# A change to a kernel

A Trainium2 kernel in Tile. Each change is traced through the code before it is run; then its result is given, and at the end why.

## The inputs

From the reference program:

~~~python
D_MODEL = 1024
BATCH = 1
SEQ = 1024
DEPTH = 1
PLE_DIM = 256
RMS_EPS = 1e-6
RWKV_HEADS = 8
RWKV_HEAD_DIM = 64
RWKV_WIDTH = RWKV_HEADS * RWKV_HEAD_DIM
DECAY_LORA = 64
AAA_LORA = 64
GATE_LORA = 128
GN_EPS = 64e-5
RWKV_COLS = 3 * RWKV_WIDTH + DECAY_LORA + AAA_LORA + GATE_LORA
DIFF_HEADS = 4
DIFF_HEAD_DIM = 64
DIFF_QK_WIDTH = DIFF_HEADS * 2 * DIFF_HEAD_DIM
DIFF_V_DIM = 2 * DIFF_HEAD_DIM
DIFF_V_WIDTH = DIFF_HEADS * DIFF_V_DIM
DIFF_COLS = 2 * DIFF_QK_WIDTH + DIFF_V_WIDTH
ROPE_THETA = 10000.0
Q_BLOCK = 128
GATE_COLS = 2 * D_MODEL
IN_COLS = RWKV_COLS + DIFF_COLS + GATE_COLS
N_GROUPS = 4
EXPERTS_PER_GROUP = 8
N_EXPERTS = N_GROUPS * EXPERTS_PER_GROUP
TOP_K = 2
EXPERT_FF = 512
ROW_BLOCK = 128
kernel_name = 'hybrid_rwkv7_diffattn_hmoe_block'
~~~

The reference program's inputs, by name, type and shape:

~~~text
x: float32 [1, 1024, 1024]
p: float32 [1, 1, 1024, 256]
norm_mix: float32 [1, 1024]
w_in: float32 [1, 1024, 5376]
rwkv_mu: float32 [1, 1792]
rwkv_w0: float32 [1, 512]
rwkv_w2: float32 [1, 64, 512]
rwkv_a0: float32 [1, 512]
rwkv_a2: float32 [1, 64, 512]
rwkv_g2: float32 [1, 128, 512]
rwkv_k_k: float32 [1, 512]
rwkv_k_a: float32 [1, 512]
rwkv_r_k: float32 [1, 8, 64]
rwkv_ln_w: float32 [1, 512]
rwkv_ln_b: float32 [1, 512]
q_norm: float32 [1, 64]
k_norm: float32 [1, 64]
lambda_q1: float32 [1, 64]
lambda_k1: float32 [1, 64]
lambda_q2: float32 [1, 64]
lambda_k2: float32 [1, 64]
subln_w: float32 [1, 128]
w_branch_rwkv: float32 [1, 512, 1024]
w_branch_diff: float32 [1, 512, 1024]
w_out: float32 [1, 1024, 1024]
norm_ffn: float32 [1, 1024]
w_group: float32 [1, 1024, 4]
b_group: float32 [1, 4]
w_expert_router: float32 [1, 1024, 32]
b_expert_router: float32 [1, 32]
w_gate: float32 [1, 32, 1024, 512]
w_up: float32 [1, 32, 1024, 512]
w_down: float32 [1, 32, 512, 1024]
norm_ple: float32 [1, 1024]
w_ple_gate: float32 [1, 1024, 1024]
w_ple_proj: float32 [1, 256, 1024]
~~~

## The kernel

This version passes the check below. Parts that the changes do not touch are left out, as marked.

~~~python
import math
from contextlib import ExitStack
from itertools import chain
import concourse.bass as bass
import concourse.tile as tile
from concourse import mybir
import concourse._compat as _compat
def _warn_once_fixed(msg, *args, **kwargs):
    pass
_compat.warn_once_per_call_stack = _warn_once_fixed
_compat.log.warn_once_per_call_stack = _warn_once_fixed
try:
    bass.log.warn_once_per_call_stack = _warn_once_fixed
except Exception:
    pass
F32 = mybir.dt.float32
F32R = mybir.dt.float32r
I32 = mybir.dt.int32
AF = mybir.ActivationFunctionType
OP = mybir.AluOpType
AX = mybir.AxisListType
PSUM = bass.MemoryType.PSUM
DRAM = bass.MemoryType.DRAM
S = 1024
D = 1024
NT = S // 128
KT = D // 128
W = 512
RC = 1792
DC = 1536
NH = 8
EPS = 1e-6
GN_EPS = 64e-5
NEG = -3.0e38
C0 = math.exp(-0.5)
LAM_INIT = 0.8 - 0.6
NE = 32
FF = 512
def bcast_rows(ap, n, parts=128, off=0):
    return bass.AP(tensor=ap.tensor, offset=ap.offset + off, ap=[[0, parts], [1, n]])
class Kern:
    def __init__(self, ctx, tc, A, out, dbg=None):
        self.ctx, self.tc, self.nc, self.A, self.out = ctx, tc, tc.nc, A, out
        self.dbg = dbg or {}
        self.pcv = 3
        self.atn, self.w1gap, self.w1n, self.fln = 2.6, 4, 1.5, 0.6
    def pool(self, name, bufs=1, space=None, ctx=None, side="left"):
        kw = {"reuse_waits": "tile", "side": side} if space is None else {"space": space}
        return (ctx or self.ctx).enter_context(self.tc.tile_pool(name=name, bufs=bufs, **kw))
    def mm3(self, ps, lh, ll, rh, rl, start, stop):
        mm = self.nc.tensor.matmul
        mm(ps, lh, rh, start=start, stop=False)
        mm(ps, lh, rl, start=False, stop=False)
        mm(ps, ll, rh, start=False, stop=stop)
    def split(self, hi, lo, src, scale=None):
        nc = self.nc
        if scale is None:
            nc.scalar.activation(hi, src, AF.Copy)
            nc.vector.tensor_tensor(lo, src, hi.bitcast(F32), op=OP.subtract)
        else:
            nc.scalar.activation(hi, src, AF.Copy, scale=scale)
            nc.vector.scalar_tensor_tensor(lo, src, scale, hi.bitcast(F32), op0=OP.mult, op1=OP.subtract)
    def rsqrt(self, pool, x, n, tag):
        nc = self.nc
        y = pool.tile([128, n], F32, name=tag + "y", tag=tag + "y")
        t = pool.tile([128, n], F32, name=tag + "t", tag=tag + "t")
        yi, xi = y.bitcast(I32), x.bitcast(I32)
        nc.vector.tensor_scalar(yi, xi, 1, None, op0=OP.arith_shift_right)
        nc.vector.tensor_scalar(yi, yi, -1.0, float(0x5F3759DF), op0=OP.mult, op1=OP.add)
        for _ in range(3):
            nc.vector.tensor_mul(t, y, y)
            nc.vector.scalar_tensor_tensor(t, t, -0.5, x, op0=OP.mult, op1=OP.mult)
            nc.vector.scalar_tensor_tensor(y, t, 1.5, y, op0=OP.add, op1=OP.mult)
        return y
    def consts(self):
        nc, A = self.nc, self.A
        cp = self.pool("consts")
        self.cp = cp
        jp = cp.tile([128, 128], F32, name="jp")
        nc.gpsimd.iota(jp, pattern=[[1, 128]], base=0, channel_multiplier=-1,
                       allow_small_or_imprecise_dtypes=True)
        self.jp = jp
        ident = cp.tile([128, 128], F32, name="ident")
        nc.vector.tensor_scalar(ident, jp, 0.0, None, op0=OP.is_equal)
        self.ident = ident
        self.mask = cp.tile([128, 512], F32, name="gmask")
        for b in range(4):
            nc.vector.tensor_scalar(self.mask[:, b * 128:(b + 1) * 128], jp, 0.0, None,
                                    op0=OP.is_ge if b % 2 else OP.is_gt)
    def wkv_consts(self, cp):
        nc, A = self.nc, self.A
        jp = self.jp
        pidx = cp.tile([128, 1], F32, name="pidx")
        nc.gpsimd.iota(pidx, pattern=[[0, 1]], base=0, channel_multiplier=1,
                       allow_small_or_imprecise_dtypes=True)
        self.ht = cp.tile([128, 2], F32, name="ht")
        nc.vector.tensor_scalar(self.ht[:, 0:1], pidx, 64.0, -C0, op0=OP.is_ge, op1=OP.mult)
        nc.vector.tensor_scalar(self.ht[:, 1:2], pidx, 64.0, -C0, op0=OP.is_lt, op1=OP.mult)
        self.tmat = cp.tile([128, 128], F32, name="tmat")
        nc.vector.tensor_scalar(self.tmat, self.mask[:, 128:256], -C0, None, op0=OP.mult)
        nc.vector.tensor_scalar(self.tmat, self.tmat, self.ht[:, 1:2], None, op0=OP.subtract)
        self.mu = cp.tile([128, RC], F32, name="mu")
        nc.sync.dma_start(self.mu, bcast_rows(A["rwkv_mu"], RC))
        self.wa0 = cp.tile([128, 2 * W], F32, name="wa0")
# ... lines 105 to 107 left out
        self.wa2 = cp.tile([128, W], F32, name="wa2")
        nc.sync.dma_start(self.wa2[:64], A["rwkv_w2"][0])
        nc.sync.dma_start(self.wa2[64:], A["rwkv_a2"][0])
        self.g2 = cp.tile([128, W], F32, name="g2")
        nc.sync.dma_start(self.g2, A["rwkv_g2"][0])
    def wkv_rows(self, cp, names):
        for nm in names:
            t = cp.tile([128, W], F32, name=nm)
            self.nc.sync.dma_start(t, bcast_rows(self.A["rwkv_" + nm], W))
            setattr(self, nm, t)
    def stage_a(self, q, mid):
        nc, A = self.nc, self.A
        nm = q.tile([128, D], F32, name="nmix")
        xs = []
        ss = q.tile([128, NT], F32, name="xss")
        sq = q.tile([128, D], F32, name="xsq")
        for t in range(NT):
            x = q.tile([128, D], F32, name=f"xt{t}")
            nc.sync.dma_start(x, A["x"][0, t * 128:(t + 1) * 128, :])
            xs.append(x)
            if t == 3:
                nc.sync.dma_start(nm, bcast_rows(A["norm_mix"], D))
                mid()
        for g in range(2):
            gs = slice(4 * g, 4 * g + 4)
            for t in range(4 * g, 4 * g + 4):
                nc.scalar.activation(sq, xs[t], AF.Square, accum_out=ss[:, t:t + 1])
# ... lines 135 to 140 left out
    def transpose_split(self, src, hi, lo, n, off):
        nc = self.nc
        for b in range(0, n, 4):
            ps = self.ps.tile([128, 4, 128], F32, name="tp", tag="sb"[b // 4], bufs=3)
            for i in range(4):
                nc.tensor.transpose(ps[:, i, :], src[:, (b + i) * 128:(b + i + 1) * 128], self.ident)
            self.split(hi[:, b:b + 4, off:off + 128], lo[:, b:b + 4, off:off + 128], ps)
    def load_w(self, src, c0, n):
        nc = self.nc
        hi = self.wp.tile([128, KT, 256], F32R, name="whi", bufs=2)
        lo = self.wp.tile([128, KT, 256], F32R, name="wlo", bufs=2)
        for b in range(2):
            raw = self.wp.tile([128, KT // 2, 256], F32, name="wraw", bufs=1)
            ks = slice(4 * b, 4 * b + 4)
            nc.sync.dma_start(raw, src[b * 512:(b + 1) * 512, c0:c0 + n].rearrange("(k p) n -> p k n", p=128))
            self.split(hi[:, ks], lo[:, ks], raw)
        return hi, lo
    def inproj_tok(self, w, dst, row0, dcol):
        nc = self.nc
        hi, lo = w
        for t2 in range(NT // 2):
            ps = self.ps.tile([128, 2, 256], F32, name="pj", tag="a", bufs=2)
# ... lines 163 to 169 left out
            ev = self.wp.tile([128, 2, 256], F32, name="pjev", bufs=2)
# ... lines 171 to 174 left out
    def rwkv_setup(self):
        nc = self.nc
        q = self.wk
        self.ln_w = q.tile([128, W], F32, name="ln_w")
        nc.sync.dma_start(self.ln_w, bcast_rows(self.A["rwkv_ln_w"], W))
        self.Sb = []
        for i in range(2):
            s = q.tile([128, 4, 128], F32, name=f"S{i}", tag=f"S{i}", bufs=1)
            nc.gpsimd.memset(s, 0.0)
            self.Sb.append(s)
        self.Xd, self.XdT = [], []
        for i in range(2):
            if i == 0:
                a = q.tile([128, NH, 128], F32, name=f"Xd{i}", tag=f"Xd{i}", bufs=1)
                nc.gpsimd.memset(a, 0.0)
                self.Xd.append(a)
            b = q.tile([128, NH, 128], F32, name=f"XT{i}", tag=f"XT{i}", bufs=1)
            nc.gpsimd.memset(b, 0.0)
            self.XdT.append(b)
    def rwkv_prep(self, c):
        nc, q = self.nc, self.wq
        T = lambda n, shape, bufs=1: q.tile(shape, F32, name=n, tag=n, bufs=bufs)
        R = lambda n: q.tile([128, W], F32, name=n, tag="row", bufs=self.rowb)
        P = T(f"P{c % 2}", [128, RC], 1)
        nc.sync.dma_start(P, self.prd[c * 128 + 1:c * 128 + 129, :])
        Q = T("Q", [128, RC], 1)
# ... lines 201 to 211 left out
        pl = self.ps.tile([128, 512], F32, name="pl", tag="b", bufs=3)
# ... lines 213 to 218 left out
        for i in range(2):
            pu = self.ps.tile([128, W], F32, name="pu", tag="s", bufs=3)
# ... lines 221 to 226 left out
        pg = self.ps.tile([128, W], F32, name="pg", tag="s", bufs=3)
# ... lines 228 to 231 left out
        pc = self.ps.tile([128, W], F32, name="pc", tag="s", bufs=3)
# ... lines 233 to 240 left out
        pt = self.ps.tile([128, 4, 2], F32, name="pt", tag="s", bufs=3)
# ... lines 242 to 259 left out
        be = R("be")
        ka = R("ka")
        nc.gpsimd.tensor_tensor(be, kk, a, op=OP.mult)
# ... lines 263 to 277 left out
        AR = T("AR", [128, 4, 2, 128])
        BK = T("BK", [128, 4, 2, 128])
        n = 0
        for dst, srcs in ((AR, (al, rh)), (BK, (be, ka))):
            for half in range(2):
                ps = self.ps.tile([128, 2, 2, 128], F32, name="ptr", tag="b", bufs=3)
                for pp in range(2):
                    pr = 2 * half + pp
                    for i in range(2):
                        nc.tensor.transpose(ps[:, pp, i, :], srcs[i][:, pr * 128:(pr + 1) * 128], self.ident)
                if n % 2 == 0:
                    nc.scalar.activation(dst[:, 2 * half:2 * half + 2], ps, AF.Copy)
                else:
                    nc.vector.tensor_copy(dst[:, 2 * half:2 * half + 2], ps)
                n += 1
        yield
        LT = T("LT", [128, NH, 128])
        for hb in range(2):
            ps = self.ps.tile([128, 4, 128], F32, name="pLT", tag="b", bufs=3)
# ... lines 297 to 301 left out
        for b in range(4):
            sl = slice(32 * b, 32 * b + 32)
            nc.sync.dma_start(self.ld[c, :, b].rearrange("h s t -> s h t"), LT[sl, :, sl])
        nc.scalar.dma_start(self.sp["LT"][c], LT)
        for nm, t in (("AR", AR), ("BK", BK)):
            nc.scalar.dma_start(self.sp[nm][c], t)
        for nm, t in (("be", be), ("ka", ka), ("v", v), ("vb", vb), ("g", g)):
            nc.scalar.dma_start(self.sp["rows"][c, :, self.spi[nm]], t)
    def rwkv_gram(self, c, R):
        nc, q = self.nc, self.wk
        T = lambda n, shape, bufs=1: q.tile(shape, F32, name=n, tag=n, bufs=bufs)
        AR = T("AR", [128, 4, 2, 128], 2)
        BK = T("BK", [128, 4, 2, 128], 1)
        nc.sync.dma_start(BK, self.sp["BK"][c])
        nc.sync.dma_start(AR, self.sp["AR"][c])
        rw = T("rows", [128, 3, W], 2)
        nc.sync.dma_start(rw, self.sp["rows"][c, :, :3])
        rw2 = T("rows2", [128, 2, W])
        nc.sync.dma_start(rw2, self.sp["rows"][c, :, 3:])
        XT = T("LT", [128, NH, 128], 1)
        nc.sync.dma_start(XT, self.sp["LT"][c])
        G = T("G", [128, NH, 3, 128], self.gb)
        R.update({nm: rw[:, i] if i < 3 else rw2[:, i - 3] for nm, i in self.spi.items()})
        R.update(AR=AR, G=G, LT=XT)
        yield
        for h in range(NH):
# ... lines 328 to 330 left out
            ps = self.ps.tile([128, 3, 128], F32, name="pG", tag="s", bufs=3)
# ... lines 332 to 336 left out
    def rwkv_inv(self, c4, q, tag, bufs):
        nc = self.nc
        T = lambda n, shape, bufs=1: q.tile(shape, F32, name=n, tag=n, bufs=bufs)
        cs = slice(4 * c4, 4 * c4 + 4)
        big = lambda: T(tag, [128, 2, W], bufs).rearrange("p a n -> p (a n)").rearrange("p (i j) -> p i j", i=32)
        L = big()
        nc.sync.dma_start(L, self.ld[cs].rearrange("c h b s t -> (c h b) s t"))
        X = big()
# ... lines 345 to 358 left out
    def rwkv_levels(self, c, R):
        nc, q = self.nc, self.wk
        T = lambda n, shape, bufs=1: q.tile(shape, F32, name=n, tag=n, bufs=bufs)
        LT = R["LT"]
        Xd, XT = self.Xd[0], self.XdT[c % 2]
        for b in range(4):
            sl = slice(32 * b, 32 * b + 32)
            nc.sync.dma_start(Xd[sl, :, sl], self.xd[c, :, b].rearrange("h i j -> i h j"))
            nc.vector.transpose(XT[sl, :, sl], Xd[sl, :, sl])
        yield
        mm = nc.tensor.matmul
        Q = T("Q32", [128, NH, 32])
        ps = self.ps.tile([128, NH, 32], F32, name="pQ", tag="s", bufs=3)
# ... lines 372 to 378 left out
        ps = self.ps.tile([128, 2, NH, 32], F32, name="pQ2", tag="s", bufs=3)
# ... lines 380 to 389 left out
        Q = T("Q64", [128, NH, 64])
        ps = self.ps.tile([128, NH, 64], F32, name="pQ3", tag="s", bufs=3)
# ... lines 392 to 396 left out
        ps = self.ps.tile([128, NH, 64], F32, name="pQ4", tag="s", bufs=3)
# ... lines 398 to 402 left out
    def rwkv_step(self, c, R):
        nc, q = self.nc, self.wk
        T = lambda n, shape, bufs=1: q.tile(shape, F32, name=n, tag=n, bufs=bufs)
        G, AR, v, be, ka = R["G"], R["AR"], R["v"], R["be"], R["ka"]
        XT = self.XdT[c % 2]
        So, Sn = self.Sb[c % 2], self.Sb[(c + 1) % 2]
        mm = nc.tensor.matmul
        ps = self.ps.tile([128, W], F32, name="pR", tag="b", bufs=3)
# ... lines 411 to 419 left out
        ps = self.ps.tile([128, W], F32, name="pS", tag="b", bufs=3)
# ... lines 421 to 425 left out
        if c < NT - 1:
            ps = self.ps.tile([128, 4, 128], F32, name="pD", tag="b", bufs=3)
            for pr in range(4):
                cs = slice(pr * 128, (pr + 1) * 128)
                mm(ps[:, pr, :], be[:, cs], sa[:, cs], start=True, stop=False)
                mm(ps[:, pr, :], ka[:, cs], v[:, cs], start=False, stop=True)
# ... lines 432 to 440 left out
    def rwkv_out(self, c, R):
        nc, q = self.nc, self.wk
        T = lambda n, shape, bufs=1: q.tile(shape, F32, name=n, tag=n, bufs=bufs)
# ... lines 444 to 446 left out
        py = self.ps.tile([128, W], F32, name="pY", tag="b", bufs=3)
        for pr in range(4):
            if c:
                mm(py[:, pr * 128:(pr + 1) * 128], AR[:, pr, 1, :], So[:, pr, :], start=True, stop=False)
            for h in (2 * pr, 2 * pr + 1):
                o = slice(h * 64, h * 64 + 64)
                mm(py[:, o], G[:, h, 0, :], sa[:, o], start=not c, stop=False)
                mm(py[:, o], G[:, h, 2, :], v[:, o], start=False, stop=not c or bool(h % 2))
# ... lines 455 to 457 left out
        nc.vector.tensor_reduce(mn, h3(py), axis=AX.X, op=OP.add)
# ... lines 459 to 474 left out
        ps = self.ps.tile([128, 4, 128], F32, name="tpo", tag="b", bufs=3)
        for i in range(4):
            nc.tensor.transpose(ps[:, i, :], y[:, i * 128:(i + 1) * 128], self.ident)
        cs = slice(c % 4 * 128, c % 4 * 128 + 128)
        self.split(hi[:, :, cs], lo[:, :, cs], ps)
        if "o_r" in self.dbg:
            nc.sync.dma_start(self.dbg["o_r"][c * 128:(c + 1) * 128, :], y)
        yield
    def attn_consts(self, cp):
        nc, A = self.nc, self.A
        self.cneg = cp.tile([128, 512], F32, name="cneg")
        nc.gpsimd.memset(self.cneg, 0.0)
        nc.vector.tensor_scalar(self.cneg[:, 384:512], self.jp, 0.0, NEG, op0=OP.is_gt, op1=OP.mult)
        cs = cp.tile([128, NT, 128], F32, name="cs", tag="at1", bufs=1)
        nc.sync.dma_start(cs, A["rope"].rearrange("(t p) n -> p t n", p=128))
        gq = cp.tile([128, 2, 64], F32, name="gq")
# ... lines 491 to 493 left out
        self.cg = cp.tile([128, NT, 2, 64], F32, name="cg")
        self.sgn = cp.tile([128, NT, 2, 64], F32, name="sgn")
# ... lines 496 to 502 left out
        lv = cp.tile([128, 4, 64], F32, name="lv")
        for i, nm in enumerate(("lambda_q1", "lambda_k1", "lambda_q2", "lambda_k2")):
            nc.sync.dma_start(lv[:, i], bcast_rows(A[nm], 64))
        lp = cp.tile([128, 2, 64], F32, name="lp")
        nc.vector.tensor_mul(lp[:, 0], lv[:, 0], lv[:, 1])
        nc.vector.tensor_mul(lp[:, 1], lv[:, 2], lv[:, 3])
        le = cp.tile([128, 2], F32, name="le")
        nc.vector.tensor_reduce(le, lp, axis=AX.X, op=OP.add)
        nc.scalar.activation(le, le, AF.Exp)
        self.nlam = cp.tile([128, 1], F32, name="nlam")
        nc.vector.tensor_sub(self.nlam, le[:, 1:2], le[:, 0:1])
        nc.vector.tensor_scalar(self.nlam, self.nlam, -LAM_INIT, None, op0=OP.add)
        self.sub = cp.tile([128, 128], F32, name="subw")
        nc.sync.dma_start(self.sub, bcast_rows(A["subln_w"], 128))
        nc.vector.tensor_scalar(self.sub, self.sub, 1.0 - LAM_INIT, None, op0=OP.mult)
    def attn_pre(self, h, b, qk):
        nc, q = self.nc, self.at
        T = lambda n, shape, bufs=1: q.tile(shape, F32, name=n, tag=n, bufs=bufs)
        fl = lambda x: x.rearrange("p t i n -> p (t i n)")
        g64 = lambda x: x.rearrange("p t i (c n) -> p (t i c) n", c=2)
        nf = "p t i n -> p (t i) n"
        ts = slice(4 * b, 4 * b + 4)
        x = qk[:, ts]
        for i in range(2):
# ... lines 527 to 548 left out
    def attn_stack(self, qk, st):
        nc, q = self.nc, self.at
        T = lambda n, shape, bufs=1, dt=F32: q.tile(shape, dt, name=n, tag=n, bufs=bufs)
        Q = [T(f"Qs{c}", [128, S], 1, F32R) for c in range(2)]
        KH = [T(f"Kh{c}", [128, S], 1, F32R) for c in range(2)]
        KL = [T(f"Kl{c}", [128, S], 1, F32R) for c in range(2)]
        st.update(Q=Q, KH=KH, KL=KL)
        for b in range(2):
            bs = slice(b * 512, (b + 1) * 512)
            for c in range(2):
                for i in range(2):
                    ps = self.ps.tile([128, 4, 128], F32, name="tpa", tag="b", bufs=3)
# ... lines 561 to 566 left out
                    if i == 0:
                        nc.scalar.activation(Q[c][:, bs], pf, AF.Copy)
                        lo = Q[c][64:128, bs]
                        nc.vector.tensor_tensor(lo, pf[64:128], lo.bitcast(F32), op=OP.subtract)
                    else:
                        self.split(KH[c][:, bs], KL[c][:, bs], pf)
                yield
    def attention(self):
        nc, q = self.nc, self.at
        T = lambda n, shape, bufs=1, dt=F32: q.tile(shape, dt, name=n, tag=n, bufs=bufs)
        def load(h):
            qk = T("qk", [128, NT, 2, 128])
            return qk, chain(self.attn_pre(h, 0, qk), self.attn_pre(h, 1, qk))
        qk, pre = load(0)
        yield from pre
        for h in range(4):
            st = {}
# ... lines 584 to 586 left out
            if h < 3:
                qk, pre = load(h + 1)
            oh = T("oh", [128, NT, 128], 1)
            os = T("os", [128, NT], 2)
            late = None
            for t in range(NT):
# ... lines 593 to 598 left out
                if t % 2:
                    advance(pre)
            self.attn_values(NT - 1, late, v, oh, os)
            for _ in pre:
                pass
            nc.vector.tensor_scalar(os, os, 1.0 / 128, EPS, op0=OP.mult, op1=OP.add)
# ... lines 605 to 612 left out
    def attn_scores(self, t, Q, KH, KL):
        nc, q = self.nc, self.at
        T = lambda n, shape, bufs=1: q.tile(shape, F32, name=n, tag=n, bufs=bufs)
# ... lines 616 to 618 left out
        for c in range(2):
            pss = []
            mx = T("mx", [128, 4], 6)
            for b in range(nb):
                w = min(512, n - b * 512)
                ps = self.ps.tile([128, 512], F32, name="sc", tag="s", bufs=3)
                qs, ks = slice(t * 128, (t + 1) * 128), slice(b * 512, b * 512 + w)
                nc.tensor.matmul(ps[:, :w], Q[c][:, qs], KH[c][:, ks], start=True, stop=False)
                nc.tensor.matmul(ps[:, :w], Q[c][:, qs], KL[c][:, ks], start=False, stop=True)
                if b < nb - 1:
                    nc.vector.tensor_reduce(mx[:, 0:1], ps[:, :w], axis=AX.X, op=OP.max)
                else:
                    nc.vector.tensor_tensor_reduce(ps[:, :w], ps[:, :w], self.cneg[:, 512 - w:], 1.0,
                                                   mx[:, 0:1] if b else NEG, OP.add, OP.max, mx[:, 1:2])
                pss.append((ps, w))
            nc.vector.tensor_scalar(mx[:, 1:2], mx[:, 1:2], -1.0, None, op0=OP.mult)
            p = T(f"pr{c}", [128, S], 2)
# ... lines 636 to 638 left out
            if nb == 2:
                nc.vector.tensor_add(mx[:, 2:3], mx[:, 2:3], mx[:, 3:4])
            pr.append(p)
            sm.append(mx[:, 2:3])
        rc = T("rc", [128, 2], 3)
        nc.vector.reciprocal(rc[:, 0:1], sm[0])
        nc.vector.reciprocal(rc[:, 1:2], sm[1])
        nc.vector.scalar_tensor_tensor(rc[:, 1:2], rc[:, 1:2], self.nlam, sm[0], op0=OP.mult, op1=OP.mult)
        nc.vector.scalar_tensor_tensor(pr[0][:, :n], pr[1][:, :n], rc[:, 1:2], pr[0][:, :n],
                                       op0=OP.mult, op1=OP.add)
        return pr[0], rc
    def attn_values(self, t, late, v, oh, os):
        nc, q = self.nc, self.at
        T = lambda n, shape, bufs=1: q.tile(shape, F32, name=n, tag=n, bufs=bufs)
# ... lines 653 to 655 left out
        for b in range(nb):
            m = min(4, t + 1 - 4 * b)
            ps = self.ps.tile([128, 4, 128], F32, name="tpb", tag="b", bufs=3)
# ... lines 659 to 662 left out
        po = self.ps.tile([128, 128], F32, name="po", tag="b", bufs=3)
# ... lines 664 to 668 left out
    def gates(self, w, b):
        nc = self.nc
        hi, lo = w
        for j in range(2):
            for half in range(2):
                ps = self.ps.tile([128, 512], F32, name="pg8", tag="a", bufs=2)
# ... lines 675 to 678 left out
                ev = self.wp.tile([128, 512], F32, name="pjev", bufs=2)
# ... lines 680 to 683 left out
    def branch(self, i, half, oT, md):
        nc, q = self.nc, self.bp
        T = lambda n, shape, bufs=1, dt=F32: q.tile(shape, dt, name=n, tag=n, bufs=bufs)
        w = self.A[("w_branch_rwkv", "w_branch_diff")[i]]
        for j in range(KT):
# ... lines 689 to 696 left out
            ps = self.ps.tile([128, 512], F32, name="pbr", tag="a", bufs=2)
            for k in range(4):
                self.mm3(ps, wh[:, k, :], wl[:, k, :], oT[0][:, k, :], oT[1][:, k, :], start=(k == 0), stop=(k == 3))
            if i:
                nc.vector.scalar_tensor_tensor(md[:, j, :], gt, 1.0, ps, op0=OP.add, op1=OP.mult)
            else:
                m = T("btm", [128, 512], 2)
                nc.vector.scalar_tensor_tensor(m, gt, 1.0, ps, op0=OP.add, op1=OP.mult)
                nc.gpsimd.tensor_tensor(md[:, j, :], md[:, j, :], m, op=OP.add)
            yield
    def branch_diff(self, half, pool, md):
        nc = self.nc
        oT = [pool.tile([128, 4, 512], F32R, name=f"od{z}", tag=f"od{z}", bufs=1) for z in "hl"]
        for t in range(4):
            o = self.bp.tile([128, W], F32, name="orow", tag="orow", bufs=2)
            nc.sync.dma_start(o, self.od[half * 512 + t * 128:half * 512 + (t + 1) * 128, :])
            ps = self.ps.tile([128, 4, 128], F32, name="tpd", tag="a", bufs=2)
            for i in range(4):
                nc.tensor.transpose(ps[:, i, :], o[:, i * 128:(i + 1) * 128], self.ident)
            cs = slice(t * 128, t * 128 + 128)
            self.split(oT[0][:, :, cs], oT[1][:, :, cs], ps)
            yield
        yield from self.branch(1, half, oT, md)
    def load_big(self, pool, src, hi, lo, tag):
        nc = self.nc
        for k in range(KT):
            raw = pool.tile([128, D], F32, name=tag, tag=tag, bufs=2)
            nc.sync.dma_start(raw, src[k * 128:(k + 1) * 128, :])
            self.split(hi[:, k, :], lo[:, k, :], raw)
    def moe_consts(self, cp):
        nc, A = self.nc, self.A
        self.nffn = cp.tile([128, D], F32, name="nffn")
        nc.sync.dma_start(self.nffn, bcast_rows(A["norm_ffn"], D))
        self.wr = cp.tile([128, KT, 36], F32, name="wr")
        nc.sync.dma_start(self.wr[:, :, 0:4], A["w_group"][0].rearrange("(k p) n -> p k n", p=128))
        nc.sync.dma_start(self.wr[:, :, 4:36], A["w_expert_router"][0].rearrange("(k p) n -> p k n", p=128))
        nfc = cp.tile([128, KT], F32, name="nfc")
        nc.sync.dma_start(nfc, A["norm_ffn"][0].rearrange("(k p) -> p k", p=128))
        nc.vector.tensor_tensor(self.wr, self.wr, nfc[:, :, None].to_broadcast([128, KT, 36]), op=OP.mult)
        self.br = cp.tile([128, 36], F32, name="br")
        nc.sync.dma_start(self.br[:, 0:4], bcast_rows(A["b_group"], 4))
        nc.sync.dma_start(self.br[:, 4:36], bcast_rows(A["b_expert_router"], 32))
        self.desc4 = cp.tile([128, 4], F32, name="desc4")
        nc.vector.tensor_scalar(self.desc4, self.io128[:, :4], -1.0, 4.0, op0=OP.mult, op1=OP.add)
        self.desc8 = cp.tile([128, 8], F32, name="desc8")
        nc.vector.tensor_scalar(self.desc8, self.io128[:, :8], -1.0, 8.0, op0=OP.mult, op1=OP.add)
        self.ustr = cp.tile([128, 128], F32, name="ustr")
        nc.vector.tensor_scalar(self.ustr, self.jp, 0.0, None, op0=OP.is_gt)
    def out_proj(self, t, md, mm, w_hi, w_lo):
        nc, q = self.nc, self.rp
        T = lambda n, shape, bufs=1, dt=F32: q.tile(shape, dt, name=n, tag=n, bufs=bufs)
        rows = slice(t * 128, (t + 1) * 128)
        x = T("x2", [128, D], 3)
        nc.sync.dma_start(x, self.A["x"][0, rows, :])
        m_hi = mm.tile([128, KT, 128], F32R, name="mhi", tag="mhi", bufs=2)
        m_lo = mm.tile([128, KT, 128], F32R, name="mlo", tag="mlo", bufs=2)
# ... lines 753 to 755 left out
        for b in range(2):
            ps = self.ps.tile([128, 512], F32, name="pox", tag="a", bufs=2)
            cs = slice(b * 512, (b + 1) * 512)
            for k in range(KT):
                self.mm3(ps, m_hi[:, k, o:o + 128], m_lo[:, k, o:o + 128], w_hi[:, k, cs], w_lo[:, k, cs],
                         start=(k == 0), stop=(k == KT - 1))
            nc.vector.tensor_add(x[:, cs], x[:, cs], ps)
        nc.sync.dma_start(self.x2d[rows, :], x)
        if "x2" in self.dbg:
            nc.sync.dma_start(self.dbg["x2"][rows, :], x)
        h2 = mm.tile([128, D], F32, name="h2", tag="h2", bufs=2)
        ss = T("rss", [128, 1], 2)
# ... lines 768 to 770 left out
        nc.vector.scalar_tensor_tensor(h2, x, r, self.nffn, op0=OP.mult, op1=OP.mult)
        nc.sync.dma_start(self.h2d[rows, :], h2)
        hT = mm.tile([128, KT, 128], F32, name="h2T", tag="h2T", bufs=2)
        for b in range(2):
            ps = self.ps.tile([128, 4, 128], F32, name="tpr", tag="b", bufs=3)
# ... lines 776 to 779 left out
        pl = self.ps.tile([128, 36], F32, name="plg", tag="b", bufs=3)
# ... lines 781 to 786 left out
        V = nc.vector
# ... lines 788 to 823 left out
        pp = self.ps.tile([128, 32], F32, name="ppos", tag="b", bufs=3)
        nc.tensor.matmul(pp, self.ustr, ms, start=True, stop=(t == 0))
        if t:
            nc.tensor.matmul(pp, self.ones, self.mrun, start=False, stop=True)
        tmp = T("ptmp", [128, 2, 32], 2)
        V.tensor_tensor(tmp, oh[:, t], pp[:, None, :].to_broadcast([128, 2, 32]), op=OP.mult)
        V.tensor_reduce(self.pos[:, t], tmp, axis=AX.X, op=OP.add)
        for i in range(2):
            rid = T("rid", [128, 1], 2)
            V.tensor_scalar(rid, self.tokid, 2.0, float(t * 256 + i + 1), op0=OP.mult, op1=OP.add)
            P = T("ponehot", [128, 128], 2)
            R = T("rtab", [128, 32], 2)
# ... lines 836 to 838 left out
        if t == 0:
            V.tensor_copy(self.mrun, ms)
        else:
            V.tensor_add(self.mrun, self.mrun, ms)
    def ids_of(self, ps, ids, nb):
        V = self.nc.vector
        f = self.rt.tile([128, 32], F32, name="tabf", tag="tabf", bufs=2)[:, :nb]
        V.tensor_scalar(f, ps, 0.5, 8192.0, op0=OP.is_le, op1=OP.mult)
        V.scalar_tensor_tensor(f, ps, -1.0, f, op0=OP.add, op1=OP.add)
        V.tensor_copy(ids[:, 0], f)
        V.tensor_scalar(ids[:, 1], ids[:, 0], 1, None, op0=OP.arith_shift_right)
    def overflow(self, q):
        nc, V = self.nc, self.nc.vector
        T = lambda n, shape, bufs=1, dt=F32: q.tile(shape, dt, name=n, tag=n, bufs=bufs)
        ps = self.ps.tile([128, 16], F32, name="ptov", tag="b", bufs=3)
        pc = self.ps.tile([128, 32], F32, name="pcnt", tag="b", bufs=3)
        nc.tensor.matmul(pc, self.ones, self.mrun, start=True, stop=True)
        cnt = T("cnt", [128, 32])
        V.tensor_copy(cnt, pc)
        nov = T("nov", [128, 2, 32])
        V.tensor_scalar(nov[:, 0], cnt, 128.5, None, op0=OP.is_ge)
        for j in range(2, 8):
            V.tensor_scalar(nov[:, 1], cnt, 128.0 * j + 0.5, None, op0=OP.is_ge)
            V.tensor_add(nov[:, 0], nov[:, 0], nov[:, 1])
        st = T("ovst", [128, 2, 32])
        V.tensor_copy(st[:, 0], nov[:, 0])
        cur = 0
        for sh in (1, 2, 4, 8, 16):
            V.tensor_copy(st[:, 1 - cur, :sh], st[:, cur, :sh])
            V.tensor_add(st[:, 1 - cur, sh:], st[:, cur, sh:], st[:, cur, :32 - sh])
            cur = 1 - cur
        eb = T("eb", [128, 16, 32])
        V.tensor_tensor(eb, st[:, cur][:, None, :].to_broadcast([128, 16, 32]),
                        self.io128[:, :16][:, :, None].to_broadcast([128, 16, 32]), op=OP.is_le)
        ebs = T("ebs", [128, 17])
        V.tensor_reduce(ebs[:, :16], eb, axis=AX.X, op=OP.add)
        V.tensor_scalar(ebs[:, :16], ebs[:, :16], float(NE - 1), None, op0=OP.min)
        V.tensor_copy(ebs[:, 16:17], st[:, cur, 31:32])
        V.tensor_copy(self.ebi, ebs)
        V.tensor_sub(st[:, cur], st[:, cur], nov[:, 0])
        start = st[:, cur]
        pos = self.pos.rearrange("p t i -> p (t i)")
        n = 2 * NT
        w = T("ovw", [128, 4, n])
        V.tensor_scalar(w[:, 0], pos, 127.5, None, op0=OP.is_ge)
        for j in range(2, 8):
            V.scalar_tensor_tensor(w[:, 0], pos, 128.0 * j - 0.5, w[:, 0], op0=OP.is_ge, op1=OP.add)
        V.scalar_tensor_tensor(w[:, 1], w[:, 0], -128.0, pos, op0=OP.mult, op1=OP.add)
        big = T("ovb", [128, n, 32])
        V.tensor_tensor(big, self.oh.rearrange("p t i e -> p (t i) e"),
                        start[:, None, :].to_broadcast([128, n, 32]), op=OP.mult)
        V.tensor_reduce(w[:, 2], big, axis=AX.X, op=OP.add)
        V.tensor_scalar(w[:, 3], w[:, 0], 0.5, None, op0=OP.is_le)
        V.scalar_tensor_tensor(w[:, 3], w[:, 3], -100.0, w[:, 2], op0=OP.mult, op1=OP.add)
        V.scalar_tensor_tensor(w[:, 3], w[:, 0], -1.0, w[:, 3], op0=OP.add, op1=OP.add)
        rid = T("rids", [128, n])
        nc.gpsimd.iota(rid, pattern=[[256, NT], [1, 2]], base=1, channel_multiplier=2,
                       allow_small_or_imprecise_dtypes=True)
        for m in range(n):
            P = T("ponehot", [128, 128], 2)
            R = T("rtab", [128, 16], 2)
            V.tensor_scalar(P, self.io128, w[:, 1, m:m + 1], None, op0=OP.is_equal)
            V.tensor_scalar(R, self.io128[:, :16], w[:, 3, m:m + 1], rid[:, m:m + 1], op0=OP.is_equal, op1=OP.mult)
            nc.tensor.matmul(ps, P, R, start=(m == 0), stop=(m == n - 1))
        self.ids_of(ps, self.ido, 16)
    def weights(self, e):
        return [self.A[n][0, e] for n in ("w_gate", "w_up", "w_down")]
    def wdma(self, src, k, kn, cn, tag="ewr"):
        p, n = (self.ep, self.prb) if tag == "ewp" else (self.xp, self.rawb if tag == "ewr" else 1)
        raw = p.tile([128, kn * cn], F32, name=tag, tag=tag, bufs=n)
        self.nc.sync.dma_start(raw.rearrange("p (k n) -> p k n", n=cn), src[k * 128:(k + kn) * 128, :]
                               .rearrange("(k p) n -> p k n", p=128))
        return raw
    def wload(self, src, k, kn, cn, raw=None, pre="e"):
        q = self.xp
        if raw is None:
            raw = self.wdma(src, k, kn, cn, pre + "wr")
        n = self.hib if pre == "e" else 1
        hi = q.tile([128, kn * cn], F32R, name=pre + "wh", tag=pre + "wh", bufs=n)
        lo = q.tile([128, kn * cn], F32R, name=pre + "wl", tag=pre + "wl", bufs=n)
        self.split(hi, lo, raw)
        return [a.rearrange("p (k n) -> p k n", n=cn) for a in (hi, lo)]
    def chunks(self, weights, parts=1):
        wg, wu, wd = weights
        kn = 4 // parts
        up = [(w, k, kn, FF) for k in range(0, KT, kn) for w in (wg, wu)]
        return up + [(wd, k, kn // 2, D) for k in range(0, 4, kn // 2)]
    def expert_block(self, rid, tid, weights, nodep=None, raws=(), pre="e", parts=1):
        nc, q = self.nc, self.xp
        nb = 2
        T = lambda n, shape, bufs=1, dt=F32: q.tile(shape, dt, name="e" + n, tag="e" + n, bufs=bufs)
# ... lines 930 to 936 left out
        for b in range(2):
            ps = self.ps.tile([128, 4, 128], F32, name="tpx", tag="b", bufs=3)
# ... lines 939 to 941 left out
            self.split(xh[:, 4 * b:4 * b + 4, :], xl[:, 4 * b:4 * b + 4, :], ps)
        ch = self.chunks(weights, parts)
        raws = list(raws) + [None] * (len(ch) - len(raws))
        raws = iter(raws)
        ws = iter(ch)
        def nextw():
            got = next(raws)
            if isinstance(got, list):
                next(ws)
                return got
            return self.wload(*next(ws), got, pre)
        pg = self.ps.tile([128, 512], F32, name="peg", tag="a", bufs=2)
        pu = self.ps.tile([128, 512], F32, name="peu", tag="a", bufs=2)
# ... lines 955 to 964 left out
        ps = self.ps.tile([128, 4, 128], F32, name="tpy", tag="b", bufs=3)
# ... lines 966 to 971 left out
        py = [self.ps.tile([128, 512], F32, name="pey", tag="s", bufs=3) for _ in range(2)]
        kn = 2 // parts
        for n in range(2 * parts):
            hi, lo = nextw()
            for b in range(2):
                for i in range(kn):
                    k = n * kn + i
                    cs = slice(b * 512, (b + 1) * 512)
                    self.mm3(py[b], ah[:, k, :], alo[:, k, :], hi[:, i, cs], lo[:, i, cs],
                             start=(k == 0), stop=(k == 3))
# ... lines 982 to 985 left out
        if nodep is not None:
            for s in nodep:
                self.tc.declare_no_dep(st.ins, s.ins, reason="rows of other assignments")
            nodep.append(st)
    def overflow_loop(self):
        nc, tc, A = self.nc, self.tc, self.A
        n = nc.values_load(self.ebi[0:1, 16:17], min_val=0, max_val=15)
        with tc.For_i(0, n, 1) as i:
            e = nc.values_load(self.ebi[0:1, bass.ds(i, 1)], engines=[mybir.EngineType.SP],
                               min_val=0, max_val=NE - 1)
            nc.vector.tensor_copy(self.idc, self.ido[:, :, bass.ds(i, 1)].rearrange("p a b -> p (a b)"))
            ws = [A[nm][0, bass.ds(e, 1)].rearrange("o k n -> (o k) n") for nm in ("w_gate", "w_up", "w_down")]
            self.expert_block(self.idc[:, 0:1], self.idc[:, 1:2], ws, pre="o", parts=2)
    def ple_proj(self, pool):
        nc, A = self.nc, self.A
        T = lambda n, shape, bufs=2, dt=F32: self.bp.tile(shape, dt, name=n, tag=n, bufs=bufs)
        wh, wl = [pool.tile([128, 2, D], F32R, name=f"od{z}", tag=f"od{z}", bufs=1) for z in "hl"]
        for k in range(2):
            for b in range(2):
                raw = T("braw", [128, 512])
                cs = slice(b * 512, (b + 1) * 512)
                nc.sync.dma_start(raw, A["w_ple_proj"][0, k * 128:(k + 1) * 128, cs])
                self.split(wh[:, k, cs], wl[:, k, cs], raw)
        yield
        for t in range(NT):
            rows = slice(t * 128, (t + 1) * 128)
            p = T("orow", [128, 256])
            nc.sync.dma_start(p, A["p"][0, 0, rows, :])
            ps = self.ps.tile([128, 2, 128], F32, name="tpp", tag="a", bufs=2)
            for i in range(2):
                nc.tensor.transpose(ps[:, i, :], p[:, i * 128:(i + 1) * 128], self.ident)
            ph = T("bwh", [128, 2, 128], 2, F32R)
            pl = T("bwl", [128, 2, 128], 2, F32R)
            self.split(ph, pl, ps)
            for b in range(2):
                cs = slice(b * 512, (b + 1) * 512)
                o = T("btm", [128, 512])
                ps = self.ps.tile([128, 512], F32, name="ppp", tag="a", bufs=2)
                for k in range(2):
                    self.mm3(ps, ph[:, k, :], pl[:, k, :], wh[:, k, cs], wl[:, k, cs], start=(k == 0), stop=(k == 1))
                nc.scalar.activation(o, ps, AF.Copy)
                nc.scalar.dma_start(self.ppd[rows, cs], o)
                yield
    def final(self, t, w):
        nc, pool = self.nc, self.xp
        T = lambda n, shape, bufs=1, dt=F32: pool.tile(shape, dt, name=n, tag=n, bufs=bufs)
        rows = slice(t * 128, (t + 1) * 128)
        x = T("eye", [128, D], 2)
        nc.sync.dma_start(x, self.x2d[rows, :])
        y = T("ewr", [128, 2 * D], self.rawb).rearrange("p (k n) -> p k n", k=2)
        nc.sync.dma_start(y, self.yd[t * 256:(t + 1) * 256, :].rearrange("(p k) n -> p k n", k=2))
        pp = self.ep.tile([128, D], F32, name="fp", tag="ewp", bufs=self.prb)
        nc.sync.dma_start(pp, self.ppd[rows, :])
        for i in range(2):
            nc.vector.scalar_tensor_tensor(x, y[:, i], self.wt[:, t, i:i + 1], x, op0=OP.mult, op1=OP.add)
        if "x3" in self.dbg:
            nc.sync.dma_start(self.dbg["x3"][rows, :], x)
        h = self.xg[t % 2]
        ss = T("fss", [128, 1], 2)
        nc.scalar.activation(h, x, AF.Square, accum_out=ss)
        nc.vector.tensor_scalar(ss, ss, 1.0 / D, EPS, op0=OP.mult, op1=OP.add)
        r = self.rsqrt(pool, ss, 1, "fr")
        nc.vector.scalar_tensor_tensor(h, x, r, self.nple, op0=OP.mult, op1=OP.mult)
        hh = T("exh", [128, KT, 128], 2, F32R)
        hl = T("exl", [128, KT, 128], 2, F32R)
        for b in range(2):
            ps = self.ps.tile([128, 4, 128], F32, name="tpf", tag="b", bufs=3)
            for i in range(4):
                k = 4 * b + i
                nc.tensor.transpose(ps[:, i, :], h[:, k * 128:(k + 1) * 128], self.ident)
            self.split(hh[:, 4 * b:4 * b + 4, :], hl[:, 4 * b:4 * b + 4, :], ps)
        for b in range(2):
            cs = slice(b * 512, (b + 1) * 512)
            ps = self.ps.tile([128, 512], F32, name="pfg", tag="a", bufs=2)
            for k in range(KT):
                hi, lo = w[k // 2]
                self.mm3(ps, hh[:, k, :], hl[:, k, :], hi[:, k % 2, cs], lo[:, k % 2, cs],
                         start=(k == 0), stop=(k == KT - 1))
            s = T("eac", [128, FF], 2)
            nc.scalar.activation(s, ps, AF.Sigmoid)
            nc.vector.tensor_mul(s, s, pp[:, cs])
            nc.vector.tensor_add(x[:, cs], x[:, cs], s)
        nc.sync.dma_start(self.out[rows, :], x)
def advance(g):
    return next(g, StopIteration) is not StopIteration
def rope_const():
    import numpy as np
    inv = (np.float32(10000.0) ** (-np.arange(0, 64, 2, dtype=np.float32) / np.float32(64))).astype(np.float32)
    ang = np.arange(S, dtype=np.float32)[:, None] * inv[None, :]
    c, s = np.cos(ang), np.sin(ang)
    return np.ascontiguousarray(np.concatenate([c, c, -s, s], axis=1).astype(np.float32))
def CONSTS():
    return {"rope": rope_const()}
def build(tc, A, out, dbg=None):
    with ExitStack() as ctx:
        K = Kern(ctx, tc, A, out, dbg)
        nc = tc.nc
        K.ps = K.pool("psum", 1, PSUM)
        dr = K.pool("dram", 1, DRAM)
        dt = lambda n, shape, d=F32: dr.tile(shape, d, name=n)
        K.prd = dt("prd", [S + 1, RC])
        K.pdd = dt("pdd", [S, DC])
        K.ld = dt("ld", [NT, NH, 4, 32, 32])
        K.xd = dt("xd", [NT, NH, 4, 32, 32])
        K.sp = {"LT": dt("spLT", [NT, 128, NH, 128]), "AR": dt("spAR", [NT, 128, 4, 2, 128]), "BK": dt("spBK", [NT, 128, 4, 2, 128]),
                "rows": dt("sprows", [NT, 128, 5, W])}
        K.spi = {"v": 0, "be": 1, "ka": 2, "vb": 3, "g": 4}
        K.gd = dt("gd", [2 * D, S])
        K.od = dt("od", [S, W])
        K.x2d = dt("x2d", [S, D])
        K.h2d = dt("h2d", [S, D])
        K.yd = dt("yd", [2 * S, D])
        K.ppd = dt("ppd", [S, D])
        K.consts()
        rt = K.pool("rt")
        K.rt = rt
        K.oh = rt.tile([128, NT, 2, NE], F32, name="oh_all")
        K.wt = rt.tile([128, NT, 2], F32, name="wt")
        K.pos = rt.tile([128, NT, 2], F32, name="pos")
        K.mrun = rt.tile([128, NE], F32, name="mrun")
        K.ids = rt.tile([128, 2, 32], I32, name="ids")
        K.ido = rt.tile([128, 2, 16], I32, name="ido")
        K.idc = rt.tile([128, 2], I32, name="idc")
        K.ebi = rt.tile([128, 17], I32, name="ebi")
        K.hd = rt.tile([128, NT, 4, 2], F32, name="hd")
        K.io128 = rt.tile([128, 128], F32, name="io128")
        nc.gpsimd.iota(K.io128, pattern=[[1, 128]], base=0, channel_multiplier=0,
                       allow_small_or_imprecise_dtypes=True)
        K.ones = rt.tile([128, 128], F32, name="ones")
        nc.vector.memset(K.ones, 1.0)
        K.tokid = rt.tile([128, 1], F32, name="tokid")
        nc.gpsimd.iota(K.tokid, pattern=[[0, 1]], base=0, channel_multiplier=1,
                       allow_small_or_imprecise_dtypes=True)
        win = A["w_in"][0]
        L, R = ExitStack(), ExitStack()
        LP = ExitStack()
        hp = K.pool("hT", ctx=LP)
        K.hT_hi = [hp.tile([128, KT, 512], F32R, name=f"hh{i}") for i in range(2)]
        K.hT_lo = [hp.tile([128, KT, 512], F32R, name=f"hl{i}") for i in range(2)]
        K.wp = K.pool("wp", ctx=LP)
# ... lines 1126 to 1128 left out
        with ExitStack() as cx:
            sa = K.pool("sa", ctx=cx, side="right")
            K.stage_a(sa, lambda: ws.append(K.load_w(win, RC, 256)))
        wc = ExitStack()
        K.wkv_consts(K.pool("wc", ctx=wc, side="right"))
        K.at = K.pool("at", ctx=R, side="right")
        K.attn_consts(K.at)
        def dense():
            for n, (kind, b) in enumerate(order):
                if n + 1 < len(order):
                    k2, b2 = order[n + 1]
                    ws.append(K.load_w(win, col[k2] + b2 * 256, 256))
                if kind == "r":
                    g = K.inproj_tok(ws[n], K.prd, 1, b * 256)
                elif kind == "d":
                    g = K.inproj_tok(ws[n], K.pdd, 0, b * 256)
                else:
                    g = K.gates(ws[n], b)
                for _ in g:
                    yield
        def w1():
# ... lines 1150 to 1152 left out
            zt = K.wq.tile([128, RC], F32, name="Q", tag="Q", bufs=1)
# ... lines 1154 to 1156 left out
            while nxt < NT or live:
                if step % K.w1gap == 0 and nxt < NT:
                    live.append((nxt, K.rwkv_prep(nxt)))
                    nxt += 1
                for item in list(live):
                    if not advance(item[1]):
                        live.remove(item)
                        if item[0] in (3, 7):
                            live.append((-1, K.rwkv_inv(item[0] // 4, K.wq, "ua", 3)))
                step += 1
                yield
        def w2():
            Rs = [{} for _ in range(NT)]
            front = lambda c: chain(K.rwkv_gram(c, Rs[c]), K.rwkv_levels(c, Rs[c]))
            for c in range(-1, NT + 1):
                gs = [K.rwkv_step(c, Rs[c]) if 0 <= c < NT else iter(()),
                      K.rwkv_out(c - 1, Rs[c - 1]) if c > 0 else iter(()),
                      front(c + 1) if c + 1 < NT else iter(())]
                while any([advance(g) for g in gs]):
                    yield c
        def pump(g, n):
            K.credit += n
            while K.credit >= 1:
                K.credit -= 1
                if not advance(g):
                    return False
            return True
        gen, n, K.credit = K.attention(), 0, 0
        for _ in dense():
# ... lines 1186 to 1202 left out
        md = [mdp.tile([128, KT, 512], F32, name=f"md{i}") for i in range(2)]
        ob = [K.pool("ob1", ctx=B1, side="right")]
        K.bp = K.pool("bp", ctx=B1, side="right")
        ob.insert(0, K.pool("ob0", ctx=B2, side="right"))
        K.orT = [[ob[i].tile([128, 4, 512], F32R, name=f"or{i}{z}") for z in "hl"] for i in range(2)]
        K.gb = 2
        K.wk = K.pool("wk", ctx=LP)
# ... lines 1210 to 1212 left out
        K.credit = 0
        for c in w2():
            if not pump(fill, K.fln) and c >= 5:
                fill, late = late, iter(())
        for _ in chain(fill, late):
            pass
        LP.close()
        B2.close()
        K.ep = K.pool("ep")
        wop = K.pool("wop", ctx=L)
        w_hi = wop.tile([128, KT, D], F32R, name="woh")
        w_lo = wop.tile([128, KT, D], F32R, name="wol")
        K.load_big(wop, A["w_out"][0], w_hi, w_lo, "wor")
        K.prb = 5
        raws = [K.wdma(*ch, tag="ewp") for ch in K.chunks(K.weights(0))[:K.prb]]
        for _ in K.branch(0, 1, K.orT[1], md[1]):
            pass
        B1.close()
        K.rp = K.pool("rp", ctx=R, side="right")
        K.moe_consts(K.rp)
        K.ptab = K.ps.tile([128, NE], F32, name="ptab", tag="s", bufs=3)
        prev = iter(())
        for t in range(NT):
            g = K.out_proj(t, md[t // 4], K.rp, w_hi, w_lo)
            advance(g)
            advance(prev)
            prev = g
        advance(prev)
        K.ids_of(K.ptab, K.ids, 32)
        L.close()
        R.close()
        K.xp = K.pool("xp", ctx=L)
        K.rawb, K.hib = 4, 4
        K.xg = [K.xp.tile([128, D], F32, name=f"xg{i}") for i in range(2)]
        K.nblk = 0
        for t in K.xg:
            nc.gpsimd.memset(t, 0.0)
        ch = K.chunks(K.weights(0)) + K.chunks(K.weights(1))
        raws += [K.wdma(*c) for c in ch[K.prb:K.prb + K.rawb]]
        K.overflow(K.xp)
        for i in range(K.pcv):
            raws[i] = K.wload(*ch[i], raws[i])
            raws.append(K.wdma(*ch[len(raws)], tag="ewp" if i < K.prb else "ewr"))
        K.overflow_loop()
        nodep = []
        for e in range(NE):
            K.expert_block(K.ids[:, 0, e:e + 1], K.ids[:, 1, e:e + 1], K.weights(e), nodep, raws[:6])
            raws = raws[6:]
        K.nple = K.xp.tile([128, D], F32, name="nple", tag="owr", bufs=1)
        nc.sync.dma_start(K.nple, bcast_rows(A["norm_ple"], D))
        w = [K.wload(A["w_ple_gate"][0], 2 * i, 2, D) for i in range(4)]
        for t in range(NT):
            K.final(t, w)
        L.close()
_INS = ["x", "p", "norm_mix", "w_in", "rwkv_mu", "rwkv_w0", "rwkv_w2", "rwkv_a0", "rwkv_a2", "rwkv_g2",
        "rwkv_k_k", "rwkv_k_a", "rwkv_r_k", "rwkv_ln_w", "rwkv_ln_b", "q_norm", "k_norm",
        "lambda_q1", "lambda_k1", "lambda_q2", "lambda_k2", "subln_w", "w_branch_rwkv",
        "w_branch_diff", "w_out", "norm_ffn", "w_group", "b_group", "w_expert_router",
        "b_expert_router", "w_gate", "w_up", "w_down", "norm_ple", "w_ple_gate", "w_ple_proj"]
def kernel(**inputs):
    import numpy as np
    import concourse.bacc as bacc
    from concourse.bass_utils import run_bass_kernel_spmd
    nc = bacc.Bacc("TRN2", target_bir_lowering=False, num_devices=1)
    arrays, args = {}, {}
    for name in _INS:
        arrays[name] = np.ascontiguousarray(inputs[name])
    arrays.update(CONSTS())
    for name, a in arrays.items():
        args[name] = nc.dram_tensor(f"in_{name}_dram", a.shape, mybir.dt.from_np(a.dtype), kind="ExternalInput").ap()
    out = nc.dram_tensor("out_0_dram", (S, D), F32, kind="ExternalOutput").ap()
    with tile.TileContext(nc, schedule_with_timeline_sim=True) as tc:
        build(tc, args, out)
    r = run_bass_kernel_spmd(nc, [{f"in_{n}_dram": a for n, a in arrays.items()}], core_ids=[0])
    return r.results[0]["out_0_dram"].reshape(1, S, D)
~~~

## The check

Each version is built for the chip and then run in the instruction-level simulator with its race detector on. The run must end, and the outputs must be finite and agree with the reference within bounds. A version can fail by a data race, a semaphore race, a deadlock, NaN or inf, wrong values, a read of memory that it has not written, or a refusal by the build. The simulator fills memory that was never written with NaN and refuses most reads of bytes that still belong to an earlier tile. Tile gives a tile its slot at its first write; tiles of one tag take their slots in the order in which the code first writes them, while other ready work may be reordered; a deadlock over slots is found when the kernel is built.

## Change 1, to the kernel above

~~~diff
--- before.py
+++ after.py
@@ -42,7 +42,7 @@
     def __init__(self, ctx, tc, A, out, dbg=None):
         self.ctx, self.tc, self.nc, self.A, self.out = ctx, tc, tc.nc, A, out
         self.dbg = dbg or {}
-        self.pcv = 3
+        self.ovat = 8
         self.atn, self.w1gap, self.w1n, self.fln = 2.6, 4, 1.5, 0.6
     def pool(self, name, bufs=1, space=None, ctx=None, side="left"):
         kw = {"reuse_waits": "tile", "side": side} if space is None else {"space": space}
@@ -1026,16 +1026,18 @@
                 nc.scalar.activation(o, ps, AF.Copy)
                 nc.scalar.dma_start(self.ppd[rows, cs], o)
                 yield
-    def final(self, t, w):
+    def final_load(self, t):
+        rows = slice(t * 128, (t + 1) * 128)
+        xp = self.ep.tile([128, 2, D], F32, name="fxp", tag="ewp", bufs=self.prb)
+        self.nc.sync.dma_start(xp[:, 0], self.x2d[rows, :])
+        self.nc.sync.dma_start(xp[:, 1], self.ppd[rows, :])
+        return xp[:, 0], xp[:, 1]
+    def final(self, t, w, x, pp):
         nc, pool = self.nc, self.xp
         T = lambda n, shape, bufs=1, dt=F32: pool.tile(shape, dt, name=n, tag=n, bufs=bufs)
         rows = slice(t * 128, (t + 1) * 128)
-        x = T("eye", [128, D], 2)
-        nc.sync.dma_start(x, self.x2d[rows, :])
         y = T("ewr", [128, 2 * D], self.rawb).rearrange("p (k n) -> p k n", k=2)
         nc.sync.dma_start(y, self.yd[t * 256:(t + 1) * 256, :].rearrange("(p k) n -> p k n", k=2))
-        pp = self.ep.tile([128, D], F32, name="fp", tag="ewp", bufs=self.prb)
-        nc.sync.dma_start(pp, self.ppd[rows, :])
         for i in range(2):
             nc.vector.scalar_tensor_tensor(x, y[:, i], self.wt[:, t, i:i + 1], x, op0=OP.mult, op1=OP.add)
         if "x3" in self.dbg:
@@ -1249,20 +1251,21 @@
             nc.gpsimd.memset(t, 0.0)
         ch = K.chunks(K.weights(0)) + K.chunks(K.weights(1))
         raws += [K.wdma(*c) for c in ch[K.prb:K.prb + K.rawb]]
-        K.overflow(K.xp)
-        for i in range(K.pcv):
-            raws[i] = K.wload(*ch[i], raws[i])
-            raws.append(K.wdma(*ch[len(raws)], tag="ewp" if i < K.prb else "ewr"))
-        K.overflow_loop()
         nodep = []
         for e in range(NE):
             K.expert_block(K.ids[:, 0, e:e + 1], K.ids[:, 1, e:e + 1], K.weights(e), nodep, raws[:6])
             raws = raws[6:]
+            if e == K.ovat - 2:
+                K.overflow(K.xp)
+            if e == K.ovat:
+                raws = [K.wdma(*c, tag="ewp") for c in K.chunks(K.weights(e + 1))[:K.prb]]
+                K.overflow_loop()
         K.nple = K.xp.tile([128, D], F32, name="nple", tag="owr", bufs=1)
         nc.sync.dma_start(K.nple, bcast_rows(A["norm_ple"], D))
         w = [K.wload(A["w_ple_gate"][0], 2 * i, 2, D) for i in range(4)]
+        pre = [K.final_load(t) for t in range(K.prb)]
         for t in range(NT):
-            K.final(t, w)
+            K.final(t, w, *(pre[t] if t < K.prb else K.final_load(t)))
         L.close()
 _INS = ["x", "p", "norm_mix", "w_in", "rwkv_mu", "rwkv_w0", "rwkv_w2", "rwkv_a0", "rwkv_a2", "rwkv_g2",
         "rwkv_k_k", "rwkv_k_a", "rwkv_r_k", "rwkv_ln_w", "rwkv_ln_b", "q_norm", "k_norm",
~~~

### Trace

**1. The hunks.**
- `__init__`: `pcv` goes and `ovat = 8` comes in.
- `final_load`: new. It takes a `[128, 2, D]` tile under tag `ewp` in pool `ep` and fills it with two sync-queue DMAs, from `x2d` and `ppd`.
- `final`: takes `x, pp` as arguments. The `eye` and `fp` tiles and their loads go.
- `build`, before the experts: `overflow`, the three `wload` conversions with their three extra `wdma`, and `overflow_loop` are removed.
- `build`, in the expert loop: `overflow` is traced after expert 6. After expert 8, five `ewp` loads for expert 9 are traced, then `overflow_loop`.
- `build`, tail: five `final_load` tiles precede the final loop, and the other three are loaded as it runs.

**2. Does any reader of `pcv` remain?** Its printed readers were `range(K.pcv)` and nothing else; that loop is removed. `ovat` is read as `K.ovat - 2` = 6 and `K.ovat` = 8, both inside `range(32)`.

**3. Chunk bookkeeping.** `chunks` with parts=1 gives kn=4: k=0 and 4 for `wg` and `wu`, four entries, then `wd` at k=0 and 2. That makes six per expert. `raws` begins with 5 (`ewp`, chunks 0 to 4) and gains `ch[5:9]`, four `ewr` tiles.
- Expert 0 gets `raws[:6]`, chunks 0 to 5, all its own. Three remain: `ch[6:9]`, which are chunks 0 to 2 of expert 1.
- Expert 1 gets those three, and the list is padded with three `None`. `nextw` draws from `raws` and `ws` in step, so chunks 3 to 5 are loaded fresh.
- Experts 2 to 8 get an empty list and load all six.
- At e=8, after `raws = raws[6:]`, the list is replaced by chunks 0 to 4 of `K.weights(9)`.
- Expert 9 takes five and loads the sixth. Then `raws` is empty, and experts 10 to 31 load all.

Every raw meets its own chunk. The old list elements of type list no longer occur; `isinstance(got, list)` is simply false, and `wload` receives a raw tile.

**4. Slots of `ewr` and `ewp`.** `ewr` has four slots, all filled by `ch[5:9]`. The first fresh `ewr` is expert 1's chunk 3. It needs the slot of `ch[5]`, whose readers are the split in expert 0's last `nextw`, traced earlier and dependent on nothing later. No cycle follows there. The five `ewp` tiles for expert 9 need the slots of expert 0's raws, read by expert 0's splits, also earlier. Each of the five is then read in expert 9, before any further `ewp` request: the next is `final_load`. So no slot is awaited from a later instruction.

**5. Is `overflow` still given valid data at e=6?** It reads `mrun`, `pos`, `oh`, `io128` and `ones`. These live in `rt`, opened on the outer context and not closed by `L.close()`. `mrun`, `pos` and `oh` are finished by the `out_proj` loop. The printed expert code does not write them; some `expert_block` lines are left out. `overflow` writes `ebi` and, through `ids_of`, `ido`. Their first readers outside `overflow` are in `overflow_loop` at e=8, two experts later. The write still comes first.

**6. PSUM during `overflow`.** `ptov` and `pcnt` use tag `b`, three slots. `pcnt` is written first by its matmul and read by `V.tensor_copy(cnt, pc)`. `ptov` is first written at m=0 and stays open until m=15, then is read by `ids_of`. Could an expert transpose clear its bits in between? The Trainium skill's PSUM page says that a `first_mm` matmul clears the whole 2 KiB bank over the quadrants it writes. But tiles are padded to a bank, so `tpx` or `tpy` holds another bank. At m=0, `start=True` opens the group; later ones accumulate. Expert 6's `tpx` and `tpy` tiles have readers traced before, and expert 7's are requested after.

**7. The dynamic loop between experts 8 and 9.** The body uses `pre="o"` with parts=2, so the raw and split tags are `owr`, `owh` and `owl`, one slot each. Other tiles share the `e` tags with the experts. At loop entry those slots hold expert 8's tiles, whose readers are all traced before the loop. The five prefetched raws sit in `ewp`, which the loop never requests, so no body iteration can overwrite them. The body gathers into an `xg` buffer through left-out lines; which one is chosen cannot be told. Both are memset once before use, so rows skipped by an out-of-range index hold finite data, old rows included.

**8. The scatter to `yd`.** `nodep` now holds the stores of experts 0 to 8 when the loop begins. The loop passes `nodep=None`, so its store keeps tracked dependencies against those stores. Expert 9 declares no dependency against stores 0 to 8 only, and remains tracked against the loop's store. Are the pairs released still disjoint? Each expert's rows come from distinct assignments, as `reason` states, and the relocation does not change `ids`. Does `final` read `yd` too early? Stores 0 to 8 precede the loop, and its back edge drains and barriers when it iterates; when n=0, the reads remain tracked against the stores, which were never declared free of the reads. How the builder treats a `declare_no_dep` pair on either side of a loop is not shown.

**9. `final_load`.** The tile is 2·1024·4 = 8192 bytes. `ewp` raws are 2048·4 = 8192 bytes, so the tag's maximum is unchanged and `ep` stays at 5·8192 = 40960 bytes. The two DMAs write disjoint halves, columns 0 to 1023 and 1024 to 2047. `x` is a `[128, D]` view: `x[:, cs]`, the Square, the transposes' source `h` and the output DMA all have legal shapes. `pp[:, cs]` is [128, 512] against `s`.
- t=0: `pre[0]`, loaded from `x2d` rows 0 to 127 and `ppd` of the same rows, both written many phases earlier.
- t=4: the fifth slot.
- t=5: `final_load(5)` takes the slot of t=0, whose last reader is `nc.sync.dma_start(self.out[rows, :], x)` of t=0, traced before it.
- t=7: the slot of t=2, likewise.

Could the early loads deadlock behind expert 9's raws? Those are read by splits already traced. The in-place updates of `x` touch only half 0 after its DMA; the DMA page's rule that only the completion semaphore proves landing is met by the tracked read-after-write on the tile.

**10. Space in `xp`.** The tags of `overflow` and of the `o` blocks were in `xp` already. `final` drops a use of `eye` and adds none. No growth.

**11. `nple` under `owr`.** It is requested after the loop; its 1024 elements equal the loop's 2·512. The previous `owr` tile's readers are in the loop body. No reader remains open.

**12. Weighing.** No fault was found. The riskiest new access is the prefetch of expert 9's weights held across the dynamic loop; it is closed by `p, n = (self.ep, self.prb) if tag == "ewp"`, a tag the loop's `owr` requests never touch. The remaining doubt is the handling of `declare_no_dep` across the loop and the unseen `expert_block` lines. The forecast is a pass.

Verdict before the run: it passes the check (chance of passing: 85 in 100).

### Result

The version passed the check.

## Why change 1 passed

A near version deadlocked:

~~~text
DeadlockException: Deadlock detected!
Tile fxp_17399 (needed by I-17400, InstDMACopy from kernel.py::1032) is waiting for a slot of tag 'ewp' of pool 'ep' (bufs=5); all of that tag's slots are held by fxp_16682, fxp_16685, fxp_16688, fxp_16691, fxp_16694.
Tile owr_16755 (needed by I-16711, BassTileLoopBlock from kernel.py::993) is waiting for a slot of tag 'owr' (without tag= or offset=, a tile's tag is its name) of pool 'xp' (bufs=1); all of that tag's slots are held by nple_16656.
If the tiles on a line above must be live at the same time, raise bufs= for their tag or give some of them another tag.
  line 1285, in kernel: with tile.TileContext(nc, schedule_with_timeline_sim=True) as tc:
~~~

From that version to this one:

~~~diff
--- before.py
+++ after.py
@@ -43,5 +43,5 @@
         self.ctx, self.tc, self.nc, self.A, self.out = ctx, tc, tc.nc, A, out
         self.dbg = dbg or {}
-        self.pcv = 3
+        self.ovat = 8
         self.atn, self.w1gap, self.w1n, self.fln = 2.6, 4, 1.5, 0.6
     def pool(self, name, bufs=1, space=None, ctx=None, side="left"):
@@ -1256,11 +1256,13 @@
             K.expert_block(K.ids[:, 0, e:e + 1], K.ids[:, 1, e:e + 1], K.weights(e), nodep, raws[:6])
             raws = raws[6:]
-            if e == 3:
+            if e == K.ovat - 2:
                 K.overflow(K.xp)
+            if e == K.ovat:
+                raws = [K.wdma(*c, tag="ewp") for c in K.chunks(K.weights(e + 1))[:K.prb]]
+                K.overflow_loop()
         K.nple = K.xp.tile([128, D], F32, name="nple", tag="owr", bufs=1)
         nc.sync.dma_start(K.nple, bcast_rows(A["norm_ple"], D))
         w = [K.wload(A["w_ple_gate"][0], 2 * i, 2, D) for i in range(4)]
         pre = [K.final_load(t) for t in range(K.prb)]
-        K.overflow_loop()
         for t in range(NT):
             K.final(t, w, *(pre[t] if t < K.prb else K.final_load(t)))
~~~

The place that could most easily break is the one-slot tag `owr`. Inside `overflow_loop`, `wdma` requests it with `n` = 1. The tail requests it again for `K.nple = K.xp.tile([128, D], F32, name="nple", tag="owr", bufs=1)`. `nple` is read in every `final`, so its slot is free only after the last of them. Here `K.overflow_loop()` stands under `if e == K.ovat:`. The loop's `owr` readers are therefore all traced before `nple` asks for the slot.

The near version called `K.overflow_loop()` after `nple` and after `pre`. Its message says `owr_16755`, needed by the loop block I-16711, waits for the slot held by `nple_16656`. The readers of `nple` are the `final` calls, traced after that loop and dependent on it through `yd`, which the loop's blocks write and `final` reads, so the slot cannot come free. `fxp_17399`, likely the sixth `final_load`, waits on the five `ewp` slots. The holders are likely the `pre` tiles, which only the same `final` calls release. That is most likely another line of one stall, not a second fault.

The deciding rule comes from the section "The check" and the message: tiles of one tag take slots in code order, and a slot is held until its tile's readers are done. That build gave no program.

On a chip. No chip run of this version is shown, and a pass in the simulator leaves that open.

The trace in hindsight. The forecast was right. Step 11 decided it: it puts `nple` after the loop, finds the previous `owr` readers in the loop body, and its 1024 elements match 2·512. Step 12 ranks the `ewp` prefetch as riskiest; that access is closed, but the near version's message puts the loop's own wait on `owr`, which step 12 names only as not touching `ewp`. Recounted, steps 3, 4 and 9 hold: 5 + 4 raws, three left for expert 1, 5·8192 = 40960 bytes. The pass settles, for the checker and the paths that ran, the doubt in step 8 about `declare_no_dep` across the loop; it does not show step 7's unseen choice of `xg` buffer. Steps 5 and 7 rested partly on left-out `expert_block` lines.

To carry over. When a block that requests a `bufs=1` tag is moved, list every other tile of that tag and check that the earlier-requested one has its last reader before the later request, or that this reader depends on nothing that waits for the later request, above all when the block is a loop scheduled as a unit.
